# A change to a kernel

A Trainium2 kernel in raw Bass. Each change is traced through the code before it is run; then its result is given, and at the end why.

## The inputs

From the reference program:

~~~python
D_MODEL = 1024
BATCH = 1
SEQ = 256
DEPTH = 2
GLA_HEADS = 4
GLA_DK = 64
GLA_DV = 128
GLA_RANK = 16
GLA_TAU = 16.0
GLA_CHUNK = 64
DIFF_HEADS = 4
DIFF_DH = 64
DIFF_DV = 2 * DIFF_DH
Q_BLOCK = 128
REL_BUCKETS = 32
REL_MAX_DIST = 128
N_GROUPS = 4
EXPERTS_PER_GROUP = 8
N_EXPERTS = N_GROUPS * EXPERTS_PER_GROUP
TOP_K = 2
D_EXPERT = D_MODEL // 2
RMS_EPS = 1e-6
GLA_QK_W = GLA_HEADS * GLA_DK
GLA_V_W = GLA_HEADS * GLA_DV
DIFF_QK_W = DIFF_HEADS * 2 * DIFF_DH
DIFF_V_W = DIFF_HEADS * DIFF_DV
IN_SPLITS = (GLA_QK_W, GLA_QK_W, GLA_V_W, GLA_V_W, GLA_RANK, GLA_RANK,
             DIFF_QK_W, DIFF_QK_W, DIFF_V_W, D_MODEL, D_MODEL)
D_IN = GLA_QK_W * 2 + GLA_V_W * 2 + GLA_RANK * 2 + DIFF_QK_W * 2 + DIFF_V_W + D_MODEL * 2
GRID_W = 64
CTX_LEN = 256
HEAD_DIM = 128
A_HEADS = 4
A_KV_HEADS = 2
B_HEADS = 4
B_KV_HEADS = 2
Q_WIDTH = (A_HEADS + B_HEADS) * HEAD_DIM
KV_WIDTH = 2 * (A_KV_HEADS + B_KV_HEADS) * HEAD_DIM
BLOCK = 128
WINDOW = 128
ROPE_THETA = 10000.0
def setup_inputs(seed=0):
    out = dict(first_inputs(seed))
    for name, value in second_inputs(seed + 1).items():
        if name != "x":
            out[name + "_2"] = value
    return out
def setup_inputs(seed=0):
    import zlib
    import numpy as np
    out = dict(_drawn_inputs(seed))
    spreads = {}
    factors = {'b_ada': 2.966,
     'gla_b_up': 6.078,
     'gla_norm_g': 4.025,
     'diff_qnorm_g': 8.0,
     'diff_knorm_g': 8.0,
     'diff_lambda': 5.177,
     'diff_subnorm_g': 3.345,
     'b_router_group': 8.0,
     'b_router_expert': 7.818,
     'norm_g_2': 3.335,
     'q_norm_g_2': 8.0,
     'k_norm_g_2': 8.0,
     'sink_2': 8.0,
     'ffn_conv_b_2': 5.972}
    for name, (base, spread) in spreads.items():
        noise = np.random.default_rng([zlib.crc32(name.encode()), seed]).standard_normal(out[name].shape)
        drawn = base * np.exp(spread * noise) if base else spread * noise
        out[name] = __import__('jax').numpy.asarray(drawn.astype(out[name].dtype))
    for name, factor in factors.items():
        out[name] = (out[name] * factor).astype(out[name].dtype)
    return out
~~~

## The kernel

This version passes the check below. Parts that the changes do not touch are left out, as marked.

~~~python
import math
from contextlib import ExitStack
import numpy as np
import concourse.bass as bass
from concourse import mybir
F32 = mybir.dt.float32
I32 = mybir.dt.int32
F32R = mybir.dt.float32r
ALU = mybir.AluOpType
ACT = mybir.ActivationFunctionType
AXX = mybir.AxisListType.X
D = 1024
T = 256
# ... lines 14 to 20 left out
ARN = 16640
# ... lines 22 to 29 left out
def constants():
# ... lines 31 to 33 left out
    parts = [
# ... lines 35 to 53 left out
    tok = np.arange(256)
# ... lines 55 to 72 left out
class Steps:
    def __init__(self, sem, by=1):
        self.sem, self.by, self.n, self.at = sem, by, 0, {}
    def inc(self, *name):
        self.n += self.by
        if name:
            self.at[name] = self.n
        return self.sem, self.by
# ... lines 81 to 86 left out
    def now(self):
        return self.sem, self.n
# ... lines 89 to 91 left out
class Turns:
    def __init__(self, bufs):
        self.bufs, self.where, self.ends, self.before = bufs, {}, {}, {}
        self.start()
    def start(self):
        self.n, self.held = {}, [None] * len(self.bufs)
    def turn(self, *name, among=None):
        among = among or tuple(range(len(self.bufs)))
        n = self.n.get(among, 0)
        i = among[n % len(among)]
        self.n[among] = n + 1
        assert name not in self.held and (COUNTING[0] or name in self.ends), name
        self.before[name], self.held[i], self.where[name] = self.held[i], name, i
        return self.free(*name)
# ... lines 106 to 115 left out
    def until(self, name, steps, *step):
        self.ends[name] = steps, step
# ... lines 118 to 123 left out
class Lane:
    def __init__(self, op):
        self.op, self.seen = op, {}
    def wait_ge(self, sem, value):
        if sem is not None and value > self.seen.get(id(sem), 0):
            self.op.wait_ge(sem, value)
            self.seen[id(sem)] = value
# ... lines 131 to 140 left out
    def wait_ge(self, sem, value):
        return self
# ... lines 143 to 150 left out
def v3(ap, n):
    return ap.rearrange("p (k t) -> p k t", k=n)
def r128(ap):
    return ap.rearrange("(r p) -> r p", p=128)
def by_rows(w):
    return w.rearrange("(k p) f -> p k f", p=128)
def sl(k, n=256):
    return slice(k * n, (k + 1) * n)
def build(nc, A, out):
    CST_W = sum(w for _, w in CONST_COLS.values())
    with ExitStack() as ctx:
        def sb(name, shape, dt=F32):
            return ctx.enter_context(nc.sbuf_tensor(name, shape, dt))
        every = []
        def steps(name, by=1):
            every.append(Steps(ctx.enter_context(nc.semaphore(name)), by))
# ... lines 167 to 180 left out
        ident = C("ident")
        NR = 6
        cols = sb("cols", [128, NR * 128])
        xT = sb("xT", [128, 8 * T])
        hT, XH = both("hT", 8 * T)
        XLf, XL = both("XL", 8 * T)
# ... lines 187 to 195 left out
        eps = sb("eps", [128, 1])
        onec = sb("onec", [128, 1])
        diag = sb("diag", [128, 256])
# ... lines 199 to 202 left out
        ps = [ctx.enter_context(nc.psum_tensor(f"ps{i}", [128, 512], F32)) for i in range(8)]
        acc = ps[4:8]
# ... lines 205 to 209 left out
        def small(n):
            a = sm_at[0]
            sm_at[0] += n
            assert sm_at[0] <= 512
            return smal[:, a:a + n]
        def area(at=0, top=ARN):
            here = [at]
            def take(n, rounded=False):
                a = here[0]
                here[0] += n
                assert here[0] <= top, here[0]
                return (AR[:, a:a + n], ARr[:, a:a + n]) if rounded else AR[:, a:a + n]
            return take
# ... lines 223 to 231 left out
        pe_unit, act_hi, dve_lo, pool_lo = steps("pe_unit"), steps("act_hi"), steps("dve_lo"), steps("pool_lo")
        pe_norm, dve_norm, act_norm = steps("pe_norm"), steps("dve_norm"), steps("act_norm")
# ... lines 234 to 236 left out
        pe_ffn, dve_ffn, act_ffn = steps("pe_ffn"), steps("dve_ffn"), steps("act_ffn")
        pe_over, dve_over, act_over = ([steps(f"{e}_over{l}") for l in range(2)] for e in ("pe", "dve", "act"))
        q_over = [steps(f"d_over{l}", 16) for l in range(2)]
        bank = in_turn(ps[0:4])
        hbank = in_turn(ps[4:7])
        mbank = in_turn([ps[7]])
        slots = in_turn(list(range(len(slot_at))))
        his = in_turn([HB[:, i * 1024:(i + 1) * 1024] for i in range(NHB)])
        WEIGHTS, MODS_IN, ALL = (0, 1, 2, 3, 4), (5, 6, 7), (4, 5, 6, 7, 0, 1, 2, 3)
        def load(sp, name, src, k, w, among=WEIGHTS):
            sp.wait_ge(*slots.turn(*name, among=among))
            s = slots[name]
            dst = slot_at[s][0][:, 0:k * w].rearrange("p (k w) -> p k w", k=k)
            sp.op.dma_start(dst, src).then_inc(*slot_in[s].inc(*name))
# ... lines 251 to 255 left out
        def unit(name, of, k, w, sel, by):
            place[name] = len(units)
            units.append((name, of, k, w, sel, by))
        def unit_parts(name):
            _, of, k, w, sel, _ = units[place[name]]
            lo = sel(chunk(of, k, w, True))
            return his[name].rearrange("p (k w) -> p k w", k=lo.shape[1]), lo
        def lo_done(name):
            return (pool_lo if units[place[name]][5] == "pool" else dve_lo)[name]
# ... lines 265 to 270 left out
        def act_units(act, upto):
            while hi_at[0] < min(upto, len(units)):
# ... lines 273 to 277 left out
                hi = his[name].rearrange("p (k w) -> p k w", k=raw.shape[1])
                act.op.activation(hi, raw, ACT.Copy).then_inc(*act_hi.inc(*name))
                his.until(name, pe_unit, *name)
        def low_part(lane, name, of, k, w, sel, count):
            hi, lo = unit_parts(name)
            lane.wait_ge(*act_hi[name])
            lane.op.tensor_tensor(lo, sel(chunk(of, k, w)), hi.bitcast(F32), ALU.subtract).then_inc(*count.inc(*name))
        def dve_units(dve, upto):
            while lo_at[0] < min(upto, len(units)):
                name, of, k, w, sel, by = units[lo_at[0]]
                lo_at[0] += 1
                if by == "dve":
                    low_part(dve, name, of, k, w, sel, dve_lo)
# ... lines 291 to 295 left out
        def mm(pe, out_, lhsT, rhs, start, stop, **kw):
            return pe.op.matmul(out_, lhsT, rhs, start=start, stop=stop, **kw)
        def mm3(pe, out_, a, b, start, stop, **kw):
            mm(pe, out_, a[0], b[1], start, False, **kw)
            mm(pe, out_, a[1], b[0], False, False, **kw)
            return mm(pe, out_, a[0], b[0], False, stop, **kw)
        def sp_fm(sp, name, W, a0, by):
            load(sp, name, by_rows(W[:, a0:a0 + 256]), 8, 256)
            for m in range(2):
                unit((*name, m), name, 8, 256, lambda v, m=m: v[:, :, m * 128:(m + 1) * 128], by)
# ... lines 306 to 309 left out
        def pe_fm(pe, name, xh, xl, ready, evac):
            pe.wait_ge(*bank.turn(*name))
            b = bank[name]
            for m in range(2):
                wh, wl = unit_parts((*name, m))
                pe.wait_ge(*lo_done((*name, m)))
                for k in range(8):
                    pe.wait_ge(*ready(k))
                    t = mm3(pe, b[:, sl(m)], (wh[:, k, :], wl[:, k, :]), (xh[:, sl(k)], xl[:, sl(k)]), k == 0, k == 7)
                t.then_inc(*pe_unit.inc(*name, m))
            slots.until(name, pe_unit, *name, 1)
            bank.until(name, *evac)
        def pe_tm(pe, name, xh, xl, ready, evac):
            pe.wait_ge(*bank.turn(*name))
            b = bank[name]
            for q in range(2):
                wh, wl = unit_parts((*name, q))
# ... lines 327 to 359 left out
        def col(name, j=0, n=1):
            a = rowat[name] + j
            return cols[:, a:a + n]
# ... lines 363 to 445 left out
                dve.op.tensor_copy(cols[:, j * 128:j * 128 + m], bank["cols", j][:, 0:m]).then_inc(*dve_pro.inc("cols", j))
# ... lines 447 to 468 left out
                dve.op.tensor_copy(biasB[:, h * 512:(h + 1) * 512], bank["bias", h][:, :]).then_inc(*dve_pro.inc("bias", h))
# ... lines 470 to 523 left out
        def pe_mods(pe, count):
            b = ps[7]
            for n, r, k in next_mods("pe", count):
                name = ("mod", n, r, k)
                w = mod_chunk(n, r, k)
                if k == 0:
                    pe_mods_turn(pe)
                    pe.wait_ge(*mbank.turn("sum", n, r))
# ... lines 532 to 541 left out
        def dve_mods_turn(dve):
            if mod_row["dve"]:
# ... lines 544 to 547 left out
                dve.wait_ge(*dve_pro["cols", 0 if n < 2 else NR - 1])
                p4 = ps[7][:, :].rearrange("p (q j c) -> p j q c", q=4, j=4)
                if n == 2 and r == 0:
                    dve.op.tensor_tensor(mods[:, 192:208].rearrange("p (j q) -> p j q", j=4), p4[:, :, :, 16],
                                         col(bname, 0, 16).rearrange("p (j q) -> p j q", j=4), ALU.add).then_inc(*dve_mod.inc())
                dve.op.tensor_tensor(mods[:, at + r * 16:at + (r + 1) * 16].rearrange("p (j q) -> p j q", j=4),
                                     p4[:, :, :, 0], col(bname, r * 16, 16).rearrange("p (j q) -> p j q", j=4),
                                     ALU.add).then_inc(*dve_mod.inc("cols", n, r))
        def dve_mods(dve, count):
            for n, r, k in next_mods("dve", count):
                if k == 0:
                    dve_mods_turn(dve)
                if k == 7:
                    dve.wait_ge(*pe_mod["mod", n, r, 7])
# ... lines 562 to 565 left out
        def act_squares(act, tag, src, kn, n, sq, ready):
            for k in range(kn):
                act.wait_ge(*ready(k))
                act.op.activation(sq[:, k * n:(k + 1) * n], src(k), ACT.Square).then_inc(*act_norm.inc(tag, "sq", k))
        def act_root(act, tag, n, rs):
            act.wait_ge(*pe_norm[tag, "mean"])
            act.op.activation(rs[:, 0:n], bank["norm", tag][:, 0:n], ACT.Sqrt, bias=eps[:, 0:1]).then_inc(*act_norm.inc(tag, "root"))
        def pe_means(pe, tag, mat, kn, n, sq):
# ... lines 574 to 576 left out
            for k in range(kn):
                pe.wait_ge(*act_norm[tag, "sq", k])
                t = mm(pe, b[:, 0:n], C(mat), sq[:, k * n:(k + 1) * n], k == 0, k == kn - 1)
            t.then_inc(*pe_norm.inc(tag, "mean"))
            bank.until(("norm", tag), act_norm, tag, "root")
        def dve_rstd(dve, tag, n, rs):
            dve.wait_ge(*act_norm[tag, "root"])
            dve.op.reciprocal(rs[:, 0:n], rs[:, 0:n]).then_inc(*dve_norm.inc(tag, "rstd"))
            dve.wait_ge(*dve_norm[tag, "rstd"])
        class Rstd:
            def __init__(self, tag, sq, squared, banks, until):
                self.tag, self.sq, self.squared, self.banks, self.until = tag, sq, squared, banks, until
                self.st = small(2)
            @property
            def rs(self):
                return self.banks["spread", self.tag][:, 0:256]
            def pe_stats(self, pe):
                pe.wait_ge(*self.banks.turn("norm", self.tag))
                b = self.banks["norm", self.tag]
                for k in range(8):
                    pe.wait_ge(*act_norm[self.squared(k)])
                    for j in range(2):
                        a = k * 256 + j * 128
                        t = mm(pe, b[:, j:j + 1], self.sq[:, a:a + 128], C("m1024", 0, 1), k == 0 and j == 0, k == 7,
                               skip_group_check=True)
                t.then_inc(*pe_norm.inc(self.tag, "mean"))
                self.banks.until(("norm", self.tag), act_norm, self.tag, "root")
            def act_root(self, act):
                act.wait_ge(*pe_norm[self.tag, "mean"])
                act.op.activation(self.st, self.banks["norm", self.tag][:, 0:2], ACT.Sqrt,
                                  bias=eps[:, 0:1]).then_inc(*act_norm.inc(self.tag, "root"))
            def dve_diagonal(self, dve):
                dve.wait_ge(*act_norm[self.tag, "root"])
                dve.op.reciprocal(self.st, self.st).then_inc(*dve_norm.inc())
                dve.wait_ge(*dve_norm.now())
                for j in range(2):
                    dve.op.tensor_scalar(diag[:, j * 128:(j + 1) * 128], ident, self.st[:, j:j + 1], None,
                                         ALU.mult).then_inc(*dve_norm.inc(self.tag, "diagonal"))
            def pe_spread(self, pe):
                pe.wait_ge(*self.banks.turn("spread", self.tag))
                pe.wait_ge(*q_cst0["all"])
                pe.wait_ge(*dve_norm[self.tag, "diagonal"])
                mm(pe, self.rs, C("ones"), diag[:, :], True, True).then_inc(*pe_norm.inc(self.tag, "spread"))
                self.banks.until(("spread", self.tag), *self.until)
        class NormMod:
            def __init__(self, tag, src, ready, dst, g, scale, shift, mod, sq, split=False):
                self.tag, self.src, self.ready, self.dst, self.g = tag, src, ready, dst, g
                self.scale, self.shift, self.mod, self.sq, self.split = scale, shift, mod, sq, split
                self.coef = small(8)
                self.full = sq if split else dst
                self.r = Rstd(tag, sq, lambda k: (tag, "sq", k), bank, (dve_norm, tag, "scaled", 7))
# ... lines 628 to 633 left out
            def act_apply(self, act):
                act.wait_ge(*dve_norm[self.tag, "coef"])
                for k in range(8):
                    act.wait_ge(*dve_norm[self.tag, "scaled", k])
                    act.op.activation(self.full[:, sl(k)], self.full[:, sl(k)], ACT.Identity, scale=self.coef[:, k:k + 1],
                                      bias=self.shift[:, k:k + 1]).then_inc(*act_norm.inc(self.tag, "out", k))
# ... lines 640 to 643 left out
            def act_high(self, act, k):
                act.wait_ge(*act_norm[self.tag, "out", k])
                act.op.activation(XH[:, sl(k)], self.sq[:, sl(k)], ACT.Copy).then_inc(*act_norm.inc(self.tag, "high", k))
            def pe(self, pe, gap=0):
                self.r.pe_stats(pe)
                self.r.pe_spread(pe)
                pe_mods(pe, gap)
# ... lines 651 to 654 left out
            def dve_coef(self, dve):
                dve.wait_ge(*dve_mod[self.mod])
                dve.op.scalar_tensor_tensor(self.coef, self.scale, 1.0, self.g, ALU.add, ALU.mult).then_inc(*dve_norm.inc(self.tag, "coef"))
# ... lines 658 to 662 left out
            def dve_scale(self, dve, low=True):
                dve.wait_ge(*pe_norm[self.tag, "spread"])
                for k in range(8):
                    dve.op.tensor_tensor(self.full[:, sl(k)], self.src[:, sl(k)], self.r.rs,
                                         ALU.mult).then_inc(*dve_norm.inc(self.tag, "scaled", k))
                    if self.split and low and k >= 3:
                        self.dve_low(dve, k - 3)
            def dve_low(self, dve, k):
                dve.wait_ge(*act_norm[self.tag, "high", k])
                dve.op.tensor_tensor(XL[:, sl(k)], self.sq[:, sl(k)], XH[:, sl(k)].bitcast(F32),
                                     ALU.subtract).then_inc(*dve_norm.inc(self.tag, "low", k))
            def done(self, k):
                return dve_norm[self.tag, "low", k] if self.split else act_norm[self.tag, "out", k]
        def act_halves(act, tag, hi, src, ready, n=8):
            for k in range(n):
                act.wait_ge(*ready(k))
                act.op.activation(hi[:, sl(k)], src[:, sl(k)], ACT.Copy).then_inc(*act_norm.inc(tag, "high", k))
        def dve_halves(dve, tag, hi, lo, src, n=8):
            for k in range(n):
                dve.wait_ge(*act_norm[tag, "high", k])
                dve.op.tensor_tensor(lo[:, sl(k)], src[:, sl(k)], hi[:, sl(k)].bitcast(F32),
                                     ALU.subtract).then_inc(*dve_norm.inc(tag, "low", k))
        def halves_done(tag):
            return lambda k: dve_norm[tag, "low", k]
        class Mixer:
            pass
        def mixer_bufs(l, full):
            m = Mixer()
            m.full = full
            take = area()
# ... lines 693 to 713 left out
            m.asq, m.ars = [m.cum[0], m.qT], [m.cum[1], m.kT]
            m.bsq, m.brs = [m.vt[:, 0:512], m.cum[0]], [m.vt[:, 512:1024], m.cum[1]]
            m.ga = [z_az[:, sl(g, 512)] for g in range(4)] + [m.lg[:, sl(g, 512)] for g in range(2)] + [nrm[:, sl(g, 512)] for g in range(2)]
            m.gmix, m.gmixr = z_az, z_azr
            m.ahi, m.alo = ggr, qT_kTr
            m.pr = m.lr[:, 0:128]
            m.ob = ki
            m.wt = in_turn([qd[:, 0:512], qd[:, 512:1024]])
            m.s = in_turn([stt[:, n * 512:(n + 1) * 512] for n in range(3)])
            m.gq, m.gcol, m.gs, m.lt = small(1), small(1), small(1), small(8)
            m.dec, m.sx, m.mb = small(16), small(18), small(8)
# ... lines 725 to 731 stand in the diff
                sp_fm(sp, (what, l, g), W, a, "pool")
            def branch(which, w, g):
                name = ("branch", l, which, g)
                load(sp, name, by_rows(w[:, g * 512:(g + 1) * 512]), 4, 512)
                for m in range(2):
                    unit((*name, m), name, 4, 512, lambda v, m=m: v[:, :, m * 256:(m + 1) * 256], "pool")
            if l == 0:
                sp_mixer_first(sp, 0)
            sp_mods(sp, 1 if l == 0 else 3)
            load(sp, ("lr", l), by_rows(W[:, 1536:1568]), 8, 32)
            fm("qk", 1, 256)
            if l == 0:
                sp_mods(sp, 1)
            sp_tm(sp, ("v", l, 0), W, 512, "pool")
            if l == 0:
                sp_mods(sp, 1)
            sp_tm(sp, ("v", l, 1), W, 768, "pool")
# ... lines 749 to 757 left out
            sp_tm(sp, ("dv", l, 0), W, 2592, "pool")
            sp_mods(sp, 2 if l == 0 else 1)
            sp_tm(sp, ("dv", l, 1), W, 2848, "pool")
# ... lines 761 to 765 left out
            for g in range(8):
                fm("gate", g, 3104 + g * 256)
                sp_mods(sp, 1)
            for which, w in (("a", A["w_branch_a"][l]), ("b", A["w_branch_b"][l])):
# ... lines 770 to 777 left out
        def dve_dproj(dve, l, m, which, g):
            name = (("dq", "dk")[which], l, g)
            dve.wait_ge(*pe_unit[(*name, 1)])
# ... lines 781 to 798 left out
        def dve_dv(dve, l, m, g):
            dve.wait_ge(*pe_unit["dv", l, g, 1])
            dve.op.tensor_copy(v3(m.dv, 2)[:, :, sl(g)], v3(bank["dv", l, g][:, :], 2)).then_inc(*dve_mix.inc("dv", l, g))
# ... lines 802 to 804 left out
        def pe_lr(pe, l, m, norm):
# ... lines 806 to 809 left out
            for k in range(8):
                pe.wait_ge(*act_norm[norm.tag, "out", k])
# ... lines 812 to 834 left out
        def act_decay(act, l, m):
# ... lines 836 to 838 left out
            act.op.activation(m.az, m.az, ACT.Ln, bias=onec[:, 0:1]).then_inc(*act_mix.inc("ln", l))
# ... lines 840 to 868 left out
        def act_keys(act, l, m):
# ... lines 870 to 872 left out
            for d in range(2):
# ... lines 874 to 876 left out
                act.op.activation(m.ki[d], m.cum[d], ACT.Exp, scale=-1.0).then_inc(*act_mix.inc("ki", l, d))
# ... lines 878 to 944 left out
        def pe_gla_out(pe, l, m, u):
            h, j = u // 2, u % 2
            f, r0 = h // 2, 64 * (h % 2)
            if j == 0:
                pe.wait_ge(*hbank.turn("gla", l, h))
# ... lines 950 to 953 left out
            for half in range(2):
                c = 2 * j + half
                for d in range(2):
# ... lines 957 to 960 left out
                    t = mm(pe, bo[:, c * 64:(c + 1) * 64], m.st[d][f][r0:r0 + 64, n * 128:(n + 1) * 128],
                           m.qd[d][r0:r0 + 64, f * 256 + c * 64:f * 256 + (c + 1) * 64], False, half == 1,
                           skip_group_check=True)
# ... lines 964 to 967 left out
        def dve_gla_out(dve, l, m, h):
            dve.wait_ge(*pe_mix["gla", l, 2 * h + 1])
            dve.op.tensor_copy(m.oT[:, sl(h)], hbank["gla", l, h][:, 0:256]).then_inc(*dve_mix.inc("o", l, h))
# ... lines 971 to 1089 left out
        def pe_branch(pe, l, m, which, g):
            tag = ("half" + which, l)
            hi, lo = (m.ahi, m.alo) if which == "a" else (XH, XL)
# ... lines 1093 to 1095 left out
            wh, wl = unit_parts(name)
# ... lines 1097 to 1106 left out
        def dve_branch(dve, l, m, which, g):
            gate = m.ga[g if which == "a" else 4 + g]
# ... lines 1109 to 1260 left out
        def dve_mixer(dve, l, m):
            M = mods[:, l * 48:(l + 1) * 48]
            lam_init = 0.8 - 0.6 * math.exp(-0.3 * l)
            dve.wait_ge(*pe_unit["qk", l, 0, 1])
            dve.op.tensor_scalar(m.qT, bank["qk", l, 0][:, :], 0.125, None, ALU.mult).then_inc(*dve_mix.inc("qk", l, 0))
# ... lines 1266 to 1268 left out
            dve.op.tensor_copy(m.kT, bank["qk", l, 1][:, :]).then_inc(*dve_mix.inc("qk", l, 1))
# ... lines 1270 to 1372 left out
            dve.op.tensor_tensor(lo[:, sl(k)], src[:, sl(k)], hi[:, sl(k)].bitcast(F32), ALU.subtract).then_inc(*dve_norm.inc(tag, "low", k))
# ... lines 1374 to 1406 left out
        def sp_moe(sp, l):
# ... lines 1408 to 1425 left out
            with sp.op.If(flag > 0):
                part = sp.part()
                for j in range(NOV):
# ... lines 1429 to 1431 left out
                    for n in range(6):
                        W, r = (W1, n) if n < 4 else (W2, n - 4)
# ... lines 1434 to 1476 left out
        def pe_stats(pe, l, m, g):
            r = hbank["router", l]
            for k in (2 * g, 2 * g + 1):
                pe.wait_ge(*act_moe["sq", l, k])
                for j in range(2):
                    a = k * 256 + j * 128
                    t = mm(pe, r[:, 72 + j:73 + j], m.sq[:, a:a + 128], C("m1024", 0, 1), False, k == 7, skip_group_check=True)
            t.then_inc(*pe_moe.inc("stats", l, g))
# ... lines 1485 to 1516 left out
        def act_router(act, l, m):
# ... lines 1518 to 1520 left out
            for j in range(2):
                act.op.activation(m.ex[:, j * 4:j * 4 + 4], lg3[:, j, 0:4], ACT.Exp, bias=m.ngm[:, j:j + 1],
                                  accum_out=m.gs[:, j:j + 1]).then_inc(*act_moe.inc("gs", l, j))
# ... lines 1524 to 1622 left out
        def act_gather(act, l, m, p):
            act.wait_ge(*m.x.turn("x", l, p))
            act.wait_ge(*pe_moe["xg", l, p, 0])
            for k in range(4):
                act.op.activation(m.x["x", l, p][:, k * 128:(k + 1) * 128], bank["xg", l, p, 0][:, k * 128:(k + 1) * 128], ACT.Identity,
                                  scale=m.coef[:, k:k + 1], bias=m.shift[:, k:k + 1]).then_inc(*act_moe.inc("xg", l, p))
# ... lines 1629 to 1726 left out
        def take_acc(pe, name, evac):
            for n in range(3):
                pe.wait_ge(*hbank.turn(name, n))
                hbank.until((name, n), *evac)
            pe.wait_ge(*mbank.turn(name))
            mbank.until((name,), *evac)
# ... lines 1733 to 1856 left out
                dve.op.tensor_copy(hv[:, 0:256], ps[0][:, 0:256]).then_inc(*D_.inc("turn", j))
# ... lines 1858 to 1870 left out
        def pe_over_all(pe, l, m):
# ... lines 1872 to 1874 left out
            for j in range(NOV):
# ... lines 1876 to 1900 left out
                for d in range(8):
                    t = mm(pe, acc[d // 2][:, sl(d % 2)], yv[0:64, d * 128:(d + 1) * 128], gv[0:64, :], False, False,
                           skip_group_check=True)
# ... lines 1904 to 1923 left out
        def sp_kv(sp, which):
            W = A["attn_w_in_2"][0]
# ... lines 1926 to 1928 left out
        def sp_attention(sp):
            W = A["attn_w_in_2"][0]
# ... lines 1931 to 1977 left out
        def dve_projkv(dve, m, which, si):
            dve.wait_ge(*pe_att["ak", which, si])
            dve.op.tensor_copy(m.k4[which][:, :, si, :], v3(bank["ak", which, si][:, :], 2)).then_inc(*dve_att.inc("raw", 2 + which, si))
        def act_projkv(act, m, which, si):
            act.wait_ge(*pe_att["av", which, si])
            act.op.activation(m.v[which][:, sl(si, 512)], bank["av", which, si][:, :], ACT.Copy).then_inc(*act_att.inc("v", which, si))
        def head_ap(m, i, g):
            return v3(m.q[i][:, sl(g, 512)], 2) if i < 2 else m.k4[i - 2][:, :, g, :]
        def act_hsquare(act, m, i, g):
            act.wait_ge(*m.tmp.turn("n", i, g))
            act.wait_ge(*dve_att["raw", i, g])
            act.op.activation(v3(m.tmp["n", i, g], 2), head_ap(m, i, g), ACT.Square).then_inc(*act_att.inc("sq", i, g))
        def act_hroot(act, m, i, g):
            act.wait_ge(*pe_att["n", i, g])
            act.op.activation(m.tmp["n", i, g], bank["n", i, g][:, :], ACT.Sqrt, bias=eps[:, 0:1]).then_inc(*act_att.inc("root", i, g))
        def pe_hnorm(pe, m, i, g):
            pe.wait_ge(*bank.turn("n", i, g))
            pe.wait_ge(*act_att["sq", i, g])
            mm(pe, bank["n", i, g][:, :], C("m128"), m.tmp["n", i, g], True, True).then_inc(*pe_att.inc("n", i, g))
            bank.until(("n", i, g), act_att, "root", i, g)
        def dve_hnorm(dve, m, i, g):
            t, ap = m.tmp["n", i, g], head_ap(m, i, g)
            dve.wait_ge(*act_att["root", i, g])
            dve.op.reciprocal(t, t).then_inc(*dve_att.inc())
            dve.wait_ge(*dve_att.now())
            dve.op.scalar_tensor_tensor(ap, ap, col("qg" if i < 2 else "kg"), v3(t, 2), ALU.mult, ALU.mult).then_inc(*dve_att.inc("normed", i, g))
# ... lines 2004 to 2009 left out
        def dve_rope(dve, m, i, g):
# ... lines 2011 to 2015 left out
            dve.op.tensor_tensor(t, v3(bank["r", i, g][:, :], 2), sinb, ALU.mult).then_inc(*dve_att.inc("swapped", i, g))
# ... lines 2017 to 2020 left out
        def pe_heads(pe, m, norm):
            pe.wait_ge(*act_norm["ctx", "out", 7])
# ... lines 2023 to 2096 left out
        def pe_attend(pe, m):
# ... lines 2098 to 2115 left out
            def values(u):
# ... lines 2117 to 2120 left out
                pe.wait_ge(*hbank.turn("ao", hh))
# ... lines 2122 to 2129 left out
        def act_attend(act, m):
            def logits(u):
# ... lines 2132 to 2134 left out
                if which:
                    act.op.activation(pp, pp, ACT.Exp, bias=st_[:, 0:1], accum_out=st_[:, 1:2]).then_inc(*act_att.inc())
                    act.op.activation(st_[:, 2:3], sinkt[:, h:h + 1], ACT.Exp, bias=st_[:, 0:1]).then_inc(*act_att.inc("exp", u))
                else:
                    act.wait_ge(*m.p.free("p", u))
                    act.op.activation(pp, bank["alog", u][:, :], ACT.Exp, bias=st_[:, 0:1], scale=128.0 ** -0.5,
                                      accum_out=st_[:, 1:2]).then_inc(*act_att.inc("exp", u))
            def turned(u):
# ... lines 2143 to 2146 left out
                act.op.activation(v3(m.pT["pT", hh], 4)[:, :, q * 128:(q + 1) * 128], v3(bank["apT", u][:, :], 4),
                                  ACT.Copy).then_inc(*act_att.inc("pT", u))
            stages(16, [logits, lambda u: None, turned, lambda u: None], lambda u: None)
        def dve_attend(dve, m):
            scale = 128.0 ** -0.5
            def logits(u):
# ... lines 2153 to 2157 left out
                if which:
                    dve.wait_ge(*q_sml["all"])
                    dve.op.tensor_scalar(pp[:, 0:256], b[:, 0:256], scale, None, ALU.mult).then_inc(*dve_att.inc())
                    dve.op.scalar_tensor_tensor(pp[:, 256:512], b[:, 256:512], scale, C("wmask", q * 256, q * 256 + 256), ALU.mult,
                                                ALU.add).then_inc(*dve_att.inc("scaled", u))
# ... lines 2163 to 2166 left out
                else:
                    dve.op.tensor_reduce(st_[:, 0:1], b[:, :], AXX, ALU.max).then_inc(*dve_att.inc())
                    dve.wait_ge(*dve_att.now())
                    dve.op.tensor_scalar(st_[:, 0:1], st_[:, 0:1], -scale, None, ALU.mult).then_inc(*dve_att.inc("amax", u))
            def norm(u):
# ... lines 2172 to 2174 left out
                    dve.op.tensor_tensor(st_[:, 1:2], st_[:, 1:2], st_[:, 2:3], ALU.add).then_inc(*dve_att.inc())
                    dve.wait_ge(*dve_att.now())
                dve.op.reciprocal(st_[:, 3:4], st_[:, 1:2]).then_inc(*dve_att.inc())
                dve.wait_ge(*dve_att.now())
                dve.op.tensor_scalar(pp, pp, st_[:, 3:4], None, ALU.mult).then_inc(*dve_att.inc("prob", u))
            def values(u):
                hh, q = u // 2, u % 2
                if q:
                    dve.wait_ge(*pe_att["ao", hh])
                    dve.op.tensor_copy(m.oT[:, sl(hh)], hbank["ao", hh][:, 0:256]).then_inc(*dve_att.inc("o", hh))
            stages(16, [logits, norm, lambda u: None, values], lambda u: dve_mods(dve, 1))
# ... lines 2186 to 2195 stand in the diff
                for m in range(2):
                    act_units(act, ahead(("out", l, g, m), 1))
        def dve_out(dve, l, hi, src):
            dve_halves(dve, ("out", l), hi, XL, src)
            for g in range(4):
# ... lines 2201 to 2235 stand in the diff
            pass
        def ffn_bufs():
            m = Ffn()
            take = area(0)
            g, a = take(2304), take(3072, True)[1]
            m.g = in_turn([g[:, n * 768:(n + 1) * 768] for n in range(3)])
            m.a = in_turn([a[:, n * 512:(n + 1) * 512] for n in range(6)])
            return m
        def sp_ffn(sp, l, a, b):
            Wu, Wd = A["ffn_w_up_2"][l], A["ffn_w_down_2"][l]
            for g in range(a, b):
                among = MODS_IN if g == 0 else ALL
                if g < 11:
                    for h in range(2):
                        a = h * 2816 + g * 256
                        load(sp, ("up", l, g, h), by_rows(Wu[:, a:a + 256]), 8, 256, among)
                    for m in range(2):
                        for h in range(2):
                            unit(("up", l, g, h, m), ("up", l, g, h), 8, 256, lambda v, m=m: v[:, :, m * 128:(m + 1) * 128], "dve")
                if g > 0:
                    name = ("dn", l, g - 1)
                    load(sp, name, by_rows(Wd[(g - 1) * 256:g * 256, :]), 2, 1024, among)
                    for m in range(2):
                        unit((*name, m), name, 2, 1024, lambda v, m=m: v[:, m:m + 1, :], "dve")
        def pe_ffn_up(pe, l, g, i):
            f = 2 * g + i
            pe.wait_ge(*bank.turn("u", l, f))
            b = bank["u", l, f]
            for h in range(2):
                name = ("up", l, g, h, i)
                wh, wl = unit_parts(name)
                pe.wait_ge(*dve_lo[name])
                for k in range(8):
                    pe.wait_ge(*dve_norm[("ffn", l), "low", k])
                    t = mm3(pe, b[:, sl(h)], (wh[:, k, :], wl[:, k, :]), (XH[:, sl(k)], XL[:, sl(k)]), k == 0, k == 7)
                t.then_inc(*pe_unit.inc(*name))
# ... lines 2272 to 2277 stand in the diff
            wh, wl = unit_parts(name)
# ... lines 2279 to 2289 stand in the diff
                slots.until(name[:-1], pe_unit, *name)
        def pe_ffn_all(pe, l, m):
            for g in range(12):
                if g < 11:
                    for i in range(2):
                        pe_ffn_up(pe, l, g, i)
                if g:
                    for i in range(2):
                        pe_ffn_down(pe, l, m, 2 * g - 2 + i)
        def act_ffn_all(act, l, m):
            for g in range(12):
                for i in range(2 if g < 11 else 0):
# ... lines 2302 to 2305 left out
                    act.wait_ge(*pe_unit["up", l, g, 1, i])
                    b, gv = bank["u", l, f], m.g["g", l, f]
                    for o, ft in ((0, f), (256, 22 + f)):
                        t = act.op.activation(gv[:, o:o + 256], b[:, o:o + 256], ACT.Identity, scale=col(f"cw{l}1", ft),
                                              bias=col(f"cb{l}", ft))
                        t.then_inc(*act_ffn.inc("mid", l, f))
                    act.wait_ge(*dve_ffn["gate", l, f])
                    act.op.activation(gv[:, 512:768], gv[:, 0:256], ACT.Tanh, scale=0.5).then_inc(*act_ffn.inc("th", l, f))
                    act.wait_ge(*m.a.turn("a", l, f))
                    act.wait_ge(*dve_ffn["full", l, f])
                    act.op.activation(m.a["a", l, f][:, 0:256], gv[:, 512:768], ACT.Copy).then_inc(*act_ffn.inc("a", l, f))
                if g:
                    for i in range(2):
                        act_units(act, ahead(("dn", l, g - 1, i), 1))
        def dve_ffn_all(dve, l, m):
            for g in range(12):
                for i in range(2 if g < 11 else 0):
                    f = 2 * g + i
                    for h in range(2):
                        dve_units(dve, ahead(("up", l, g, h, i), 1))
# ... lines 2326 to 2339 left out
                    av = m.a["a", l, f]
                    dve.wait_ge(*act_ffn["a", l, f])
                    dve.op.tensor_tensor(av[:, 256:512], tv, av[:, 0:256].bitcast(F32), ALU.subtract).then_inc(*dve_ffn.inc("a", l, f))
# ... lines 2343 to 2351 left out
        def pe_fourier(pe, norm):
# ... lines 2353 to 2355 left out
            for g in range(4):
                for j in range(2):
# ... lines 2358 to 2361 left out
                    t.then_inc(*pe_ffn.inc("U", g, j))
                    bank.until(("U", g, j), dve_ffn, "U", g, j)
            for g in range(4):
# ... lines 2365 to 2372 left out
                t.then_inc(*pe_ffn.inc("f", g))
                bank.until(("f", g), dve_ffn, "f", g)
            slots.until(("dft",), pe_ffn, "f", 3)
        def dve_fourier(dve):
            for g in range(4):
                for j in range(2):
                    dve.wait_ge(*pe_ffn["U", g, j])
                    dve.op.tensor_copy(fU[:, (2 * g + j) * 512:(2 * g + j + 1) * 512], bank["U", g, j][:, :]).then_inc(*dve_ffn.inc("U", g, j))
            for g in range(4):
                dve.wait_ge(*pe_ffn["f", g])
                dve.op.tensor_copy(fT[:, sl(g, 512)], bank["f", g][:, :]).then_inc(*dve_ffn.inc("f", g))
        ot = area(0)(2048)
        def pe_output(pe, last):
            for j in range(2):
                for k4 in range(2):
                    pe.wait_ge(*bank.turn("final", j, k4))
                    for k in range(4):
                        pe.wait_ge(*last.done(4 * k4 + k))
                        a = (4 * k4 + k) * 256 + j * 128
                        t = pe.op.transpose(bank["final", j, k4][:, k * 128:(k + 1) * 128], xT[:, a:a + 128], ident)
                    t.then_inc(*pe_ffn.inc("final", j, k4))
                    bank.until(("final", j, k4), dve_ffn, "final", j, k4)
        def dve_output(dve):
            for j in range(2):
                for k4 in range(2):
                    a = j * 1024 + k4 * 512
                    dve.wait_ge(*pe_ffn["final", j, k4])
# ... lines 2400 to 2405 left out
        mix = [mixer_bufs(0, biasB), mixer_bufs(1, area(0)(2048))]
        moe = [moe_bufs(0), moe_bufs(1)]
        att, ffn = attention_bufs(), ffn_bufs()
        hcT = AR[:, ARN - 2048:ARN]
        nsq = area(0)(2048)
        def x_pro(k):
            return dve_pro["xT", k // 2 * 2]
        norm1, normA, normF = [], [], []
        for l in range(2):
            M = mods[:, l * 48:(l + 1) * 48]
            norm1.append(NormMod(("n1", l), xT, x_pro if l == 0 else lambda k: dve_moe["x", 0, k], hT, col(f"n1{l}", 0, 8),
                                 M[:, 8:16], M[:, 0:8], ("cols", l, 0), nsq if l else biasB, True))
        normC = NormMod("ctx", hcT, lambda k: act_pro["ctx", k // 2 * 2], hcT, col("ng00", 0, 8), mods[:, 200:208],
                        mods[:, 192:200], ("cols", 2, 0), nsq)
        postA, postF = [], []
        for l in range(2):
# ... lines 2422 to 2431 stand in the diff
            for l in range(2):
                sp_mixer(sp, l)
                if l == 1:
                    load(sp, ("ctx",), A["ctx_2"][0].rearrange("(j p) d -> p j d", p=128), 2, 1024)
                sp_moe(sp, l)
            sp_mods(sp, 2)
            sp_attention(sp)
            series()
            sp_out(sp, 0, 0, 1)
            sp_mods(sp, 1)
            sp_out(sp, 0, 1, 2)
            sp_mods(sp, 1)
# ... lines 2444 to 2454 left out
        def pe_program(pe):
# ... lines 2456 to 2467 left out
            for l in range(2):
# ... lines 2469 to 2474 left out
                postA[l].pe(pe)
                normF[l].pe(pe)
                pe_ffn_all(pe, l, ffn)
                postF[l].pe(pe)
            pe_output(pe, postF[1])
        def act_program(act):
            act_prologue(act)
            for l in range(2):
# ... lines 2483 to 2485 left out
                act_units(act, ahead(("qk", l, 0, 0)))
# ... lines 2487 to 2495 left out
            act_out(act, 0, att.hi, att.oT, lambda k: dve_att["o", k])
            for l in range(2):
# ... lines 2498 to 2501 left out
                postA[l].act(act)
                normF[l].act(act)
                act_ffn_all(act, l, ffn)
                postF[l].act(act)
        def dve_program(dve):
            dve_prologue(dve)
            for l in range(2):
                if l == 0:
                    norm1[0].r.dve_diagonal(dve)
                    norm1[0].dve_scale(dve, False)
                    dve_mods(dve, 8)
# ... lines 2513 to 2518 stand in the diff
                dve_mixer(dve, l, mix[l])
                dve_router(dve, l, moe[l])
                dve_moe_all(dve, l, moe[l])
            dve_heads(dve, att, normA[0])
            dve_units(dve, ahead(("out", 0, 0, 0)))
            dve_attend(dve, att)
            dve_out(dve, 0, att.hi, att.oT)
            for l in range(2):
                if l == 1:
                    normA[1].dve(dve)
                    dve_units(dve, ahead(("out", 1, 0, 0)))
# ... lines 2530 to 2533 left out
                postA[l].dve(dve)
                normF[l].dve(dve)
                dve_ffn_all(dve, l, ffn)
                postF[l].dve(dve)
# ... lines 2538 to 2600 left out
~~~

## The check

Each version is built for the chip and then run in the instruction-level simulator with its race detector on. The run must end, and the outputs must be finite and agree with the reference within bounds. A version can fail by a data race, a semaphore race, a deadlock, NaN or inf, wrong values, a read of memory that it has not written, or a refusal by the build. The simulator fills memory that was never written with NaN and refuses most reads of bytes that still belong to an earlier tile. The race detector takes semaphore waits and drains, with what follows from them, as order. Queue order serves between TensorE's matmuls and transposes, except in the row-tile case below; on another engine it does not order a compute instruction's write after an earlier compute instruction's read, whatever the distance. It also counts as data races, when nothing orders them, two engines on one PSUM bank and 32-partition quadrant, reads included; two matmuls from different row tiles of one tiling mode into one bank and quadrant; and two Pool instructions in which different Q7 cores both read or both write the same 16 partitions, the cores being counted from each operand's start partition. A wait on an engine's compute instruction covers its earlier compute instructions. Most reads of SBUF or PSUM bytes last written under another tensor's name are refused, padding included.

## Change 1, to the kernel above

~~~diff
--- before.py
+++ after.py
@@ -725,7 +725,7 @@
             return m
         def sp_mixer_first(sp, l):
             series()
-            sp_fm(sp, ("qk", l, 0), A["w_in"][l], 0, "pool")
+            sp_fm(sp, ("qk", l, 0), A["w_in"][l], 0, "dve" if l == 0 else "pool")
         def sp_mixer(sp, l):
             W = A["w_in"][l]
             def fm(what, g, a):
@@ -2186,10 +2186,28 @@
         def sp_out(sp, l, a, b):
             W = A["attn_w_out_2"][0] if l == 0 else A["fourier_w_out_2"][0]
             for g in range(a, b):
-                sp_fm(sp, ("out", l, g), W, g * 256, "dve")
+                name, r, c = ("out", l, g), g % 2 * 512, g // 2 * 512
+                load(sp, name, by_rows(W[r:r + 512, c:c + 512]), 4, 512)
+                for m in range(2):
+                    unit((*name, m), name, 4, 512, lambda v, m=m: v[:, m * 2:(m + 1) * 2, :], "dve")
         def pe_out(pe, l, hi):
-            for g in range(4):
-                pe_fm(pe, ("out", l, g), hi, XL, halves_done(("out", l)), (dve_norm, ("pA", l), "scaled", 2 * g + 1))
+            for c in range(2):
+                for j in range(2):
+                    pe.wait_ge(*bank.turn("out", l, c, j))
+                for k in range(8):
+                    name = ("out", l, 2 * c + k // 4, k // 2 % 2)
+                    wh, wl = unit_parts(name)
+                    pe.wait_ge(*lo_done(name))
+                    pe.wait_ge(*dve_norm[("out", l), "low", k])
+                    for j in range(2):
+                        a = slice(k * 256 + j * 128, k * 256 + j * 128 + 128)
+                        t = mm3(pe, bank["out", l, c, j][:, :], (hi[:, a], XL[:, a]), (wh[:, k % 2, :], wl[:, k % 2, :]), k == 0, k == 7)
+                    if k % 2:
+                        t.then_inc(*pe_unit.inc(*name))
+                    if k % 4 == 3:
+                        slots.until(name[:-1], pe_unit, *name)
+                for j in range(2):
+                    bank.until(("out", l, c, j), dve_norm, ("pA", l), "sum")
         def act_out(act, l, hi, src, ready):
             act_halves(act, ("out", l), hi, src, ready)
             for g in range(4):
@@ -2201,35 +2219,52 @@
                 for m in range(2):
                     dve_units(dve, ahead(("out", l, g, m), 1))
         class PostNorm:
-            def __init__(self, tag, y, summed, banks, g, gate, mod):
-                self.tag, self.y, self.summed, self.g, self.gate, self.mod = tag, y, summed, g, gate, mod
-                take = area(0)
-                self.sq, self.rs, self.coef = take(2048), take(256), small(8)
-                self.r = Rstd(tag, self.sq, lambda k: (tag, "sq", k // 2), banks, (dve_norm, tag, "rs"))
+            def __init__(self, tag, order, y, summed, banks, g, gate, mod):
+                self.tag, self.order, self.y, self.summed, self.banks = tag, order, y, summed, banks
+                self.g, self.gate, self.mod = g, gate, mod
+                take = area(8192)
+                self.tok, self.sq = take(2048), take(2048)
+                self.parts, self.rs, self.coef = small(4), small(2), small(8)
             def act(self, act):
+                act.op.activation(self.rs[:, 0:1], eps[:, 0:1], ACT.Sqrt).then_inc(*act_norm.inc())
+                for j, c in self.order:
+                    act.wait_ge(*self.summed(j, c))
+                    act.op.activation(self.sq[:, sl(2 * j + c, 512)], self.y(j, c)[:, :], ACT.Square,
+                                      accum_out=self.parts[:, 2 * j + c:2 * j + c + 1]).then_inc(*act_norm.inc(self.tag, "sq"))
+                act.wait_ge(*dve_norm[self.tag, "sum"])
+                act.op.activation(self.rs, self.rs, ACT.Sqrt, bias=eps[:, 0:1], scale=1.0 / 1024).then_inc(*act_norm.inc(self.tag, "root"))
+            def pe(self, pe):
+                pe.wait_ge(*dve_norm[self.tag, "diagonal"])
                 for p in range(4):
-                    act.wait_ge(*self.summed(p))
-                    act.op.activation(self.sq[:, sl(p, 512)], self.y(p)[:, :], ACT.Square).then_inc(*act_norm.inc(self.tag, "sq", p))
-                self.r.act_root(act)
-            def pe(self, pe):
-                self.r.pe_stats(pe)
-                self.r.pe_spread(pe)
+                    pe.wait_ge(*self.banks.turn("back", self.tag, p))
+                    b = self.banks["back", self.tag, p]
+                    for k in (2 * p, 2 * p + 1):
+                        for j in range(2):
+                            a = k % 2 * 256 + j * 128
+                            t = mm(pe, b[:, a:a + 128], self.tok[:, j * 1024 + k * 128:j * 1024 + (k + 1) * 128],
+                                   diag[:, j * 128:(j + 1) * 128], True, True)
+                    t.then_inc(*pe_norm.inc(self.tag, "back", p))
+                    self.banks.until(("back", self.tag, p), dve_norm, self.tag, "x", 2 * p + 1)
             def dve(self, dve):
                 dve.wait_ge(*dve_mod[self.mod])
                 dve.op.tensor_tensor(self.coef, self.gate, self.g, ALU.mult).then_inc(*dve_norm.inc())
-                self.r.dve_diagonal(dve)
-                dve.wait_ge(*pe_norm[self.tag, "spread"])
-                dve.op.tensor_copy(self.rs, self.r.rs).then_inc(*dve_norm.inc(self.tag, "rs"))
-                dve.wait_ge(*dve_norm[self.tag, "rs"])
+                for j, c in self.order:
+                    dve.wait_ge(*self.summed(j, c))
+                    a = j * 1024 + c * 512
+                    dve.op.tensor_copy(self.tok[:, a:a + 512], self.y(j, c)[:, :]).then_inc(*dve_norm.inc())
+                dve.wait_ge(*act_norm[self.tag, "sq"])
+                p2 = v3(self.parts, 2)
+                dve.op.tensor_tensor(self.rs, p2[:, :, 0], p2[:, :, 1], ALU.add).then_inc(*dve_norm.inc(self.tag, "sum"))
+                dve.wait_ge(*act_norm[self.tag, "root"])
+                dve.op.reciprocal(self.rs, self.rs).then_inc(*dve_norm.inc())
+                dve.wait_ge(*dve_norm.now())
+                for j in range(2):
+                    dve.op.tensor_scalar(diag[:, j * 128:(j + 1) * 128], ident, self.rs[:, j:j + 1], None,
+                                         ALU.mult).then_inc(*dve_norm.inc(self.tag, "diagonal"))
                 for k in range(8):
-                    dve.op.scalar_tensor_tensor(self.sq[:, sl(k)], self.y(k // 2)[:, sl(k % 2)], self.coef[:, k:k + 1], self.rs, ALU.mult,
-                                                ALU.mult).then_inc(*dve_norm.inc(self.tag, "scaled", k))
-                    if k:
-                        self.dve_add(dve, k - 1)
-                self.dve_add(dve, 7)
-            def dve_add(self, dve, k):
-                dve.wait_ge(*dve_norm[self.tag, "scaled", k])
-                dve.op.tensor_tensor(xT[:, sl(k)], xT[:, sl(k)], self.sq[:, sl(k)], ALU.add).then_inc(*dve_norm.inc(self.tag, "x", k))
+                    dve.wait_ge(*pe_norm[self.tag, "back", k // 2])
+                    dve.op.scalar_tensor_tensor(xT[:, sl(k)], self.banks["back", self.tag, k // 2][:, sl(k % 2)], self.coef[:, k:k + 1],
+                                                xT[:, sl(k)], ALU.mult, ALU.add).then_inc(*dve_norm.inc(self.tag, "x", k))
             def done(self, k):
                 return dve_norm[self.tag, "x", k]
         class Ffn:
@@ -2272,6 +2307,9 @@
                 if i:
                     slots.until(name[:-1], pe_unit, *name)
             bank.until(("u", l, f), dve_ffn, "taps", l, f)
+        TOKENS_FIRST, FEATURES_FIRST = ((0, 0), (0, 1), (1, 0), (1, 1)), ((0, 0), (1, 0), (0, 1), (1, 1))
+        def ffn_summed(l, j, c):
+            return pe_unit["dn", l, 10, 1] if (j, c) == TOKENS_FIRST[-1] else pe_ffn["sum", l, j, c]
         def pe_ffn_down(pe, l, m, f):
             name = ("dn", l, f // 2, f % 2)
             av = m.a["a", l, f]
@@ -2279,11 +2317,12 @@
             pe.wait_ge(*dve_lo[name])
             pe.wait_ge(*dve_ffn["a", l, f])
             if f == 0:
-                take_acc(pe, ("ffn", l), (dve_norm, ("pF", l), "scaled", 7))
-            for d in range(8):
-                c = slice(d * 128, (d + 1) * 128)
-                t = mm3(pe, acc[d // 2][:, sl(d % 2)], (wh[:, 0, c], wl[:, 0, c]), (av[:, 0:256], av[:, 256:512]),
-                        f == 0 and d % 2 == 0, f == 21, skip_group_check=True)
+                take_acc(pe, ("ffn", l), (dve_norm, ("pF", l), "sum"))
+            for j, c in TOKENS_FIRST:
+                t = mm3(pe, acc[2 * j + c][:, :], (av[:, j * 128:(j + 1) * 128], av[:, 256 + j * 128:384 + j * 128]),
+                        (wh[:, 0, sl(c, 512)], wl[:, 0, sl(c, 512)]), f == 0, f == 21)
+                if f == 21 and (j, c) != TOKENS_FIRST[-1]:
+                    t.then_inc(*pe_ffn.inc("sum", l, j, c))
             t.then_inc(*pe_unit.inc(*name))
             m.a.until(("a", l, f), pe_unit, *name)
             if f % 2:
@@ -2422,10 +2461,11 @@
             M = mods[:, 96 + 48 * l:144 + 48 * l]
             normA.append(NormMod(("nA", l), xT, (lambda k: dve_moe["x", 1, k]) if l == 0 else (lambda k: postF[0].done(k)), hT,
                                  col(f"ng{l}0", 0, 8), M[:, 8:16], M[:, 0:8], ("cols", 2 + l, 0), nsq))
-            postA.append(PostNorm(("pA", l), lambda p, l=l: bank["out", l, p], lambda p, l=l: pe_unit["out", l, p, 1], hbank, col(f"ng{l}1", 0, 8), M[:, 16:24], ("cols", 2 + l, 1)))
+            postA.append(PostNorm(("pA", l), FEATURES_FIRST, lambda j, c, l=l: bank["out", l, c, j],
+                                  lambda j, c, l=l: pe_unit["out", l, 2 * c + 1, 1], hbank, col(f"ng{l}1", 0, 8), M[:, 16:24], ("cols", 2 + l, 1)))
             normF.append(NormMod(("ffn", l), xT, lambda k, l=l: postA[l].done(k), hT, col(f"ng{l}2", 0, 8), M[:, 32:40], M[:, 24:32],
                                  ("cols", 2 + l, 2), nsq, True))
-            postF.append(PostNorm(("pF", l), lambda p: acc[p], lambda p, l=l: pe_unit["dn", l, 10, 1], bank, col(f"ng{l}3", 0, 8), M[:, 40:48], ("cols", 2 + l, 2)))
+            postF.append(PostNorm(("pF", l), TOKENS_FIRST, lambda j, c: acc[2 * j + c], lambda j, c, l=l: ffn_summed(l, j, c), bank, col(f"ng{l}3", 0, 8), M[:, 40:48], ("cols", 2 + l, 2)))
         def sp_program(sp):
             sp_prologue(sp)
             sp_mods(sp, 8)
@@ -2513,6 +2553,8 @@
                     dve_mods_turn(dve)
                     norm1[0].dve_coef(dve)
                     for k in range(8):
+                        if k % 4 == 0:
+                            dve_units(dve, k // 4 + 1)
                         norm1[0].dve_low(dve, k)
                 else:
                     norm1[l].dve(dve, 3)
~~~

### Trace

1. The hunks, in order.
- `sp_mixer_first`: the low halves of units `("qk",0,0,m)` move from Pool (`pool_lo`) to VectorE (`dve_lo`).
- `sp_out`: chunks become `[512,512]` blocks, `k=4, w=512`, two units of two row-blocks each.
- `pe_out`: token-major output into `bank["out",l,c,j]` (ps0–3), released by `dve_norm[("pA",l),"sum"]`.
- `PostNorm`: new `tok` and `sq` at `area(8192)`, and `parts`, `rs`, `coef` from `small`. ScalarE squares `y(j,c)` with `accum_out`. VectorE copies `y(j,c)` to `tok`. TensorE turns the result back through `diag` into "back" banks.
- `TOKENS_FIRST`, `FEATURES_FIRST`, `ffn_summed`: orders and semaphore lookups.
- `pe_ffn_down`: token-major into `acc[2j+c]`, new `pe_ffn["sum",l,j,c]`, release at "sum".
- Constructors: `postA` reads `bank`, turns back in `hbank`. `postF` reads `acc`, turns back in `bank`.
- `dve_program`: `dve_units(dve,1)` at k=0 and `dve_units(dve,2)` at k=4.

2. The first qk units. `lo_done` selects by `units[...][5]`, so `pe_fm` now waits on `dve_lo`. `low_part` waits on `act_hi[name]`. `act_units(act, ahead(("qk",l,0,0)))` stands after left-out lines 2483–2485, which presumably hold the norm. At k=0 VectorE has already issued `dve_scale(dve, False)` and `dve_coef`, the two printed things that `act_apply` waits for. `act_high` waits only on `act_norm`. No cycle shows in the printed lines. Whether units 0 and 1 are exactly these two cannot be read off the printed lines, since some, `series()` among them, are left out.

3. `sp_out` and `pe_out` indices.
- g=0: r=0, c=0. g=1: r=512, c=0. g=2: r=0, c=512. g=3: r=512, c=512.
- In `pe_out`, c=0, k=0: name `(0,0)`, `wh[:,0,:]`, rows 0–127.
- k=3: `(0,1)`, `wh[:,1,:]`, row-block 3, rows 384–511.
- k=4: g=1, m=0, rows 512–639.
- c=1, k=7: g=3, m=1, rows 896–1023, columns 512–1023.
- A unit is 2×512 = 1024 elements, the size of a `his` buffer. A chunk is 2048, as 8×256 was.
- `lhsT` is `hi[:, k*256+j*128 : +128]`, shape [128,128]. `rhs` is [128,512], and the output is [128,512] fp32, one whole bank.
- Each j has its own bank, so `start` at k=0 clears no other group's bits.
The product is x·W with tokens on partitions, which matches `y(j,c)`.

4. Bank release in `pe_out`. Four turns take the four buffers of `ps[0:4]`. All four are released at "sum", which depends on `act_norm[tag,"sq"]` and follows the four `tok` copies on VectorE. "sum" needs c=1 to finish. The c=1 turns wait for earlier holders, not for c=0's banks, because the turns are four consecutive ones among four buffers. The slots are released at k=3 and k=7 by `pe_unit[g,1]`, which is incremented at those odd k. No deadlock arises here.

5. `pe_ffn_down`. `wh[:,0,sl(c,512)]` is [128,512] out of a unit of [1,1024]. `av[:, j*128:+128]` is the high half and `av[:, 256+j*128 : 384+j*128]` the low half. Each `acc[2j+c]` holds one group, started at f=0 and stopped at f=21. At f=21, `(0,0)`, `(0,1)` and `(1,0)` get a `pe_ffn` increment. `(1,1)` gets only the `pe_unit` increment after the loop, so each matmul carries one increment. `ffn_summed` picks these accordingly.

6. ScalarE and VectorE on `y(j,c)` in `postA[0]`. The two loops are:
- ScalarE: `act.wait_ge(*self.summed(j, c))`, then `activation(self.sq[...], self.y(j, c)[:, :], ACT.Square, ...)`.
- VectorE: `dve.wait_ge(*self.summed(j, c))`, then `tensor_copy(self.tok[:, a:a+512], self.y(j, c)[:, :])`.

Trips in `FEATURES_FIRST`:
- (0,0): both wait on `pe_unit["out",0,1,1]` and both read `bank["out",0,0,0]`, all 128 partitions.
- (1,0): the same value, both read `bank["out",0,0,1]`.
- (1,1), the last: `pe_unit["out",0,3,1]`, both read `bank["out",0,1,1]`.

Does anything order the two reads? VectorE's waits before the copies are `dve_mod[self.mod]`, its own count, and `summed`, a TensorE count. Its wait `act_norm[self.tag,"sq"]` comes after all four copies. ScalarE's only wait on VectorE, `dve_norm[self.tag,"sum"]`, comes after all four squares.

Could an earlier wait carry the order? VectorE's earlier `low_part` waits on `act_hi` and `dve_halves` waits on `act_norm[...,"high"]`. Both are increments that ScalarE issues before `postA[l].act`. In the other direction, ScalarE's waits up to the square are on TensorE counts that precede the copy. The `pe_unit["out",...]` matmuls depend on `dve_lo` and "low", which VectorE issues before `postA[l].dve`.

In the old code the second reader of `y` came after `dve_diagonal`, which waited on `act_norm[tag,"root"]` and so followed every square. That chain now lies after the copies.

The Trainium skill, in "PSUM — Partial Sum Buffer", states that two engines on one bank and quadrant collide, a ScalarE read with a VectorE read included. The check counts such a pair as a data race. Neither read is ordered before the other on any schedule, so this is a race on the first `out` bank.

7. `postF` repeats the pattern on `acc[2j+c]` (ps4–7). Both engines wait on `ffn_summed(l,j,c)` and read the same bank, which gives the same race later in the run.

8. The table-loading `Sqrt` into `self.rs[:,0:1]`. It reads `eps`, which the norms already use, and increments `act_norm` before the squares. VectorE's write of `self.rs` follows the wait on `act_norm[tag,"sq"]`. That name is overwritten on each trip, so it holds the fourth square's count, and the wait covers the earlier write. ScalarE's second `Sqrt` waits on "sum", and the reciprocal waits on "root". The `rs` chain is ordered throughout.

9. `parts` index `2j+c`. `v3(parts,2)` is [p, j, c], so `p2[:,:,0]+p2[:,:,1]` sums the two column halves per token block. `scale=1/1024` with `bias=eps` gives sqrt(mean+eps).

10. The turn back. `lhsT = tok[:, j*1024+k*128:+128]` (tokens × features) against `diag_j` gives features × tokens scaled by rstd. Several `start=True` matmuls share a bank, and none accumulates.
- In `postA`, p=0..2 take the three `hbank` buffers. p=3 reuses p=0's bank after `dve_norm[tag,"x",1]`, which needs only "back" 0.
- "diagonal" holds the second write's count and covers the `tok` copies.
- VectorE reads a "back" bank after `pe_norm[tag,"back",k//2]`, by which time all four matmuls into it are complete.
- One PSUM input per `scalar_tensor_tensor` is legal.

11. Space. `area(8192)` ends at 12288, under `ARN` = 16640. `ffn_bufs` ends at 5376 and `nsq` at 2048, so neither overlaps `tok` or `sq`. The offsets of the attention buffers and `fT` are left out. For `small`, each PostNorm goes from 8+2 = 10 columns to 4+2+8 = 14, which is 16 more in all. The total against 512 cannot be formed from the printed lines.

12. Weighing. Nothing printed points to a build refusal or a deadlock; the `small` total and the unit order of step 2 remain unseen. The fault certain on every schedule is step 6: the ScalarE square and the VectorE copy read `bank["out",0,0,0]` with no wait between them. It is met at `postA[0]`, ahead of the same pair in `postF[0]`. The forecast is a data race, as a PSUM bank conflict.

Verdict before the run: it fails with a data race (chance of passing: 4 in 100).

### Result

The version failed with a data race.

~~~text
PsumBankConflict: PSUM bank conflict (core 0): DVE READ(ps2) and the earlier Activation READ(ps2) both use PSUM bank 2, partitions 0-31, and nothing orders them: the earlier instruction is Activation instruction #694 and engine DVE is only synchronized with Activation instructions through #692.
Prior Instruction I-15179 : ACT Activation out=[dt.float32@AR_set+10240:[[16640, 128], [1, 512]], dt.float32@smal_set+249:[[512, 128], [1, 1]]] in=[dt.float32@ps2_set:[[512, 128], [1, 512]], 0, 1, 0] func=ActivationFunctionType.Square  update:S[act_norm]++1
Current Instruction I-18673 : DVE TensorCopy wait:S[pe_unit]>=116 out=[dt.float32@AR_set+8192:[[16640, 128], [1, 512]]] in=[dt.float32@ps2_set:[[512, 128], [1, 512]]]  update:S[dve_norm]++1
~~~

## Trying a fix

Step 6 found this fault. `ps2` is `bank["out", 0, 0, 0]`: ACT #694 is its square into `sq` (AR+10240), and the DVE `TensorCopy` into `tok` (AR+8192) waits only for `pe_unit` 116. DVE is synchronized with ACT through #692. Step 7's `acc` pair needs the same wait.

~~~diff
--- before.py
+++ after.py
@@ -2231,5 +2231,5 @@
                     act.wait_ge(*self.summed(j, c))
                     act.op.activation(self.sq[:, sl(2 * j + c, 512)], self.y(j, c)[:, :], ACT.Square,
-                                      accum_out=self.parts[:, 2 * j + c:2 * j + c + 1]).then_inc(*act_norm.inc(self.tag, "sq"))
+                                      accum_out=self.parts[:, 2 * j + c:2 * j + c + 1]).then_inc(*act_norm.inc(self.tag, "sq", j, c))
                 act.wait_ge(*dve_norm[self.tag, "sum"])
                 act.op.activation(self.rs, self.rs, ACT.Sqrt, bias=eps[:, 0:1], scale=1.0 / 1024).then_inc(*act_norm.inc(self.tag, "root"))
@@ -2251,7 +2251,7 @@
                 for j, c in self.order:
                     dve.wait_ge(*self.summed(j, c))
+                    dve.wait_ge(*act_norm[self.tag, "sq", j, c])
                     a = j * 1024 + c * 512
                     dve.op.tensor_copy(self.tok[:, a:a + 512], self.y(j, c)[:, :]).then_inc(*dve_norm.inc())
-                dve.wait_ge(*act_norm[self.tag, "sq"])
                 p2 = v3(self.parts, 2)
                 dve.op.tensor_tensor(self.rs, p2[:, :, 0], p2[:, :, 1], ALU.add).then_inc(*dve_norm.inc(self.tag, "sum"))
~~~

Each copy now waits for the square of its own bank, while the next square uses another bank. The last copy's wait covers all of `parts`, so the wait before the sum is not needed. ScalarE needs nothing from VectorE until "sum", so no cycle arises, and both PostNorm uses are mended. The main risk is a fault hidden so far, such as `tok` at 8192 overlapping attention or Fourier buffers whose offsets are left out. Chance of passing: 77 in 100.

The patched version passed the check.

The pass confirms the missing order between each square and the copy from its bank; the patched version was not run on a chip. The patch cures the fault and keeps the whole change. It gives up the overlap of square and copy on one bank. The order could also go the other way, with each square in `act` waiting on its copy. The `acc` pair of `postF` shares the patched class, but no run tested it alone.

## Why change 1 failed

The deciding rule is in the check and in the Trainium skill, "PSUM — Partial Sum Buffer": two engines must not access one bank and quadrant at once, reads included. A shared wait on a TensorE count orders neither reader. Before the change, `self.r.dve_diagonal(dve)` supplied the order.

A chip would be harmed where the reads overlap: that page reports `PSUM_COLLISION`, status 1004 and wrong data read. Where both engines already wait on one count, it releases both, so their reads can overlap.

The trace in hindsight. Step 6 decided it, with the real cause and the pair that the message names, trip (0,0).

One sentence of step 6 is false: "ScalarE's waits up to the square are on TensorE counts". `act_out` also waits on `dve_att["o", k]`, a VectorE count. It precedes the copy, so the finding stands.

Step 2 guessed at left-out lines ("presumably hold the norm", `series()`), and step 11 could not form the `small` total or the attention and `fT` offsets. The build settles `small`; the patched version keeps the unit order and `area(8192)` and passes, which settles those in the simulator.

The second pair, step 7 on `acc[2j+c]`, was not reported before the run stopped at the first. The patched version passes with it, since `postF` uses the same repaired class.

To carry over. When a change adds a second reading engine to a PSUM bank and 32-partition quadrant, or moves a read ahead of the wait that used to order it, check that waits, direct or through other engines, put one read after the other; both waiting on the same TensorE count orders neither, and two reads at the same time collide.
